# A change to a kernel

A Trainium2 kernel in raw Bass. Each change is traced through the code before it is run; then its result is given, and at the end why.

## The inputs

From the reference program:

~~~python
D_MODEL = 2048
BATCH = 1
SEQ = 256
DEPTH = 1
D_MIX = D_MODEL
D_POOL = D_MIX // 2
POOL_WINDOWS = (2, 4, 8, 16)
N_POOL_GROUPS = len(POOL_WINDOWS)
POOL_GROUP = D_POOL // N_POOL_GROUPS
D_ATTN = D_MIX - D_POOL
HEAD_DIM = 128
N_HEADS = D_ATTN // HEAD_DIM
IDX_HEADS = 16
IDX_DIM = 64
TOPK_MAX = 256
Q_BLOCK = 128
D_FF = 5632
CONV_WIDTH = 3
EPS = 1e-6
D_IN = D_POOL + 3 * D_ATTN + IDX_HEADS * IDX_DIM + IDX_DIM + IDX_HEADS
MOBA_HEADS = 8
MOBA_HEAD_DIM = 128
MOBA_WIDTH = MOBA_HEADS * MOBA_HEAD_DIM
MOBA_BLOCK = 256
MOBA_TOPK = 3
MOBA_Q_CHUNK = 64
PARTIAL_ROPE_DIM = MOBA_HEAD_DIM // 4
MLA_HEADS = 8
MLA_NOPE_DIM = 128
MLA_ROPE_DIM = 64
MLA_V_DIM = 128
MLA_Q_RANK = 512
MLA_KV_RANK = 256
MLA_WIDTH = MLA_HEADS * MLA_V_DIM
MLA_Q_BLOCK = 128
ROPE_THETA = 500000.0
D_FF_2 = -(-8 * D_MODEL // (3 * 256)) * 256
N_BRANCHES = 2
IN_SIZES = (MOBA_WIDTH, MOBA_WIDTH, MOBA_WIDTH, MLA_Q_RANK, MLA_KV_RANK, MLA_ROPE_DIM, N_BRANCHES * D_MODEL)
def setup_inputs(seed=0):
    out = dict(first_inputs(seed))
    for name, value in second_inputs(seed + 1).items():
        if name != "x":
            out[name + "_2"] = value
    return out
def setup_inputs(seed=0):
    import zlib
    import numpy as np
    out = dict(_drawn_inputs(seed))
    spreads = {}
    factors = {'pool_scale': 4.567,
     'q_norm_g': 8.0,
     'k_norm_g': 8.0,
     'ffn_norm_g': 3.956,
     'conv_b': 7.842,
     'attn_norm_2': 8.0,
     'q_norm_2': 8.0,
     'kv_norm_2': 8.0,
     'ffn_norm_2': 4.745,
     'final_norm_2': 2.813}
    for name, (base, spread) in spreads.items():
        noise = np.random.default_rng([zlib.crc32(name.encode()), seed]).standard_normal(out[name].shape)
        drawn = base * np.exp(spread * noise) if base else spread * noise
        out[name] = jnp.asarray(drawn.astype(out[name].dtype))
    for name, factor in factors.items():
        out[name] = (out[name] * factor).astype(out[name].dtype)
    return out
~~~

## The kernel

This version passes the check below. Parts that the changes do not touch are left out, as marked.

~~~python
import concourse.bass as bass
from concourse import mybir
from contextlib import ExitStack
import math
import numpy as np
F32 = mybir.dt.float32
F32R = mybir.dt.float32r
I32 = mybir.dt.int32
ALU = mybir.AluOpType
ACT = mybir.ActivationFunctionType
AX = mybir.AxisListType
P = 128
S = 256
NT = S // P
D = 2048
KT = D // P
CW = 512
KC = 2
KC_KW = 8
RING = 4
LEAD = 3
DFF = 5632
FT = DFF // P
# ... lines 24 to 27 left out
IDX_HEADS, IDX_DIM = 16, 64
KW = IDX_DIM + IDX_HEADS
# ... lines 30 to 38 left out
XT_PIECES = ((0, 1), (1, 2), (2, 4), (4, 8), (8, 12), (12, KT))
# ... lines 40 to 45 left out
def plan():
    groups, first, at, units = [], [], {}, []
    def group(*g):
        first.append(first[-1] + len(groups[-1][3]) if groups else 0)
        groups.append(g)
        return first[-1] + len(g[3])
    def put(n, *step):
        at.setdefault(n, []).append(step)
    whole = list(range(KT // KC))
    def copy_out(n, kind, *dest):
        g, lead = len(groups) - 1, 1
        put(n, "evac", kind, g, *dest)
        if kind != "stage":
# ... lines 59 to 67 left out
        if (name, half) == ("k1", 1):
            put(n + 4, "turn_copy", name, g)
            put(n + 5, "copy2", *dest)
# ... lines 71 to 77 left out
        if name in ("k1", "ka"):
            put(n + lead + (6 if name == "k1" else 8), "copy_k", u, g)
    def attend(a, which, pair):
        put(a, "scores", which, pair)
        put(a + 1, "mask", which)
        put(a + 2, "exp", which)
# ... lines 84 to 88 left out
    def residual(n, g, b, gain, quarters=None):
# ... lines 90 to 96 left out
            put(b + (7 if n < 3 else 3), "split_x", n, gain)
        else:
            put(b + 3, "times_gain", n)
        if n == 3:
            put(b + 5, "rstd")
    for n in range(4):
        put(8 + n, "square0", n)
    put(12, "rstd0")
    for n in range(2):
# ... lines 106 to 113 stand in the diff
    for half in range(2):
        for name, col in (("q1", 1024), ("k1", 2048), ("v1", 3072)):
            b = group("w_in", col + CW * half, CW, whole, "x")
            copy_out(b, "v" if name == "v1" else "stage", name, half)
            if name == "q1" and half == 0:
                for r, n in enumerate(range(12, 20)):
                    put(b + n, "topk", r)
                put(b + 20, "select")
            if name == "v1":
                attend(b + 4 - 6 * half, "one", 2 * half); attend(b + 12 - 6 * half, "one", 2 * half + 1)
    for n in range(2):
        b = group("w_in", CW * n, CW, whole, "x")
        put(b, "evac", "stage", len(groups) - 1)
        put(b + 1, "pool_d", n, len(groups) - 1); put(b + 2, "copy_d", n)
        put(b + 3, "pool_y", n); put(b + 4, "split_pool", n)
    for n in range(4):
        b = group("w_out", CW * n, CW, [0, 1, 4, 5, 6, 7, 2, 3] if n == 0 else whole, "y")
        residual(n, len(groups) - 1, b, G_FFN1, 0)
# ... lines 132 to 136 left out
    for n in range(4):
        b = group("w_down", CW * n, CW, list(range(FT // KC)), "f")
        residual(n, len(groups) - 1, b, G_ATTN2, 1)
    b = group("w_in_2", 3072, 512, whole, "x")
    put(b, "evac", "stage", len(groups) - 1); put(b + 1, "lat_square", "cq", len(groups) - 1)
    put(b + 1, "lat_blocks", "cq", len(groups) - 1)
# ... lines 143 to 146 left out
    put(b, "evac", "ckv", len(groups) - 1); put(b + 1, "lat_square", "ckv", len(groups) - 1)
    put(b + 1, "lat_blocks", "ckv", len(groups) - 1)
    for part in range(4):
        put(b + 2 + part, "move_lat", "ckv", part)
    put(b + 13, "split_lat", "ckv"); put(b + 2, "lat_rstd", "ckv"); put(b + 1, "rope", "kr", len(groups) - 1)
    put(b + 4, "turn_kr"); put(b + 5, "copy_kr")
    for name, col in (("qa", 0), ("ka", 1024), ("va", 2048)):
        b = group("w_in_2", col, CW, whole, "x")
        copy_out(b, "va" if name == "va" else "stage", name, 0)
    attend(b + 7, "moba", 0); attend(b + 15, "moba", 1)
    for n in range(3):
        b = group("w_uq_2", n, CW, [0, 1], "cq")
        copy_out(b, "stage", "qr" if n == 2 else "qn", n)
    for name, col in (("qa", 0), ("ka", 1024), ("va", 2048)):
        b = group("w_in_2", col + CW, CW, whole, "x")
        copy_out(b, "va" if name == "va" else "stage", name, 1)
    gates = [(0, 0), (1, 0), (0, 1), (1, 1), (0, 2), (1, 2), (0, 3), (1, 3)]
    for k, (ab, n) in enumerate(gates):
        if k < 4:
            b = group("w_ukv_2", CW * k, CW, [0], "ckv")
            put(b, "evac", "ukv", len(groups) - 1, k); put(b + 1, "turn_kn", k, len(groups) - 1)
# ... lines 168 to 172 left out
        put(b, "evac", "gate", len(groups) - 1, ab, n)
    for n in range(4):
        b = group("w_branch_a_2", CW * n, CW, [0, 1, 2, 3], "ya")
        put(b, "sigmoid", n); put(b, "mix_a", n, len(groups) - 1)
        b = group("w_branch_b_2", CW * n, CW, [0, 1, 2, 3], "yb")
        put(b, "mix_b", n, len(groups) - 1)
# ... lines 179 to 183 left out
    for n in range(4):
        b = group("w_out_2", CW * n, CW, whole, "m")
        residual(n, len(groups) - 1, b, G_FFN2, 2)
# ... lines 187 to 190 left out
    for n in range(4):
        b = group("w_down_2", CW * n, CW, list(range(FT // KC)), "f")
        if n < 3:
            residual(n, len(groups) - 1, b, None)
    return groups, first, at, units, up1, up2, b
# ... lines 196 to 205 left out
def two_layer_kernel(nc, a, out):
    groups, first, at, units, up1, up2, n_end = plan()
# ... lines 208 to 212 left out
    with ctx:
        def sb(name, shape, dt=F32, c=ctx):
            return c.enter_context(nc.sbuf_tensor(name, shape, dt))
        def sem(name):
            return ctx.enter_context(nc.semaphore(name))
# ... lines 218 to 220 left out
        xT_hi, xT_lo = xT[:, :, 0], xT[:, :, 1]
        w_raw = sb("w_raw", [P, RING, KC, CW])
        w_hi, w_lo = sb("w_hi", [P, RING, KC, CW], F32R), sb("w_lo", [P, RING, KC, CW], F32R)
        stage = sb("stage", [P, 2, NT, CW])
# ... lines 225 to 231 left out
        sumsq, meansq, rstd = sb("sumsq", [P, NT, 4]), sb("meansq", [P, NT]), sb("rstd", [P, NT])
# ... lines 233 to 240 left out
        with ExitStack() as r:
            with ExitStack() as s:
                x_in = sb("x_in", [P, KT, S], F32, s)
            with ExitStack() as s:
                over_y = [sb(f"over_y{k}", [P, 2 * CW], F32, s) for k in range(8)]
            y_hi, y_lo = sb("y_hi", [P, KT, S], F32R, r), sb("y_lo", [P, KT, S], F32R, r)
            with ExitStack() as q:
# ... lines 248 to 253 left out
                kdup = sb("kdup", [P, NT, P], F32, q)
                widx = sb("widx", [P, NT, IDX_HEADS], F32, q)
# ... lines 256 to 292 left out
        rel = half_a.rearrange("p a b -> p (a b)")
        last = stage[:].rearrange("p g t c -> p g (t c)")
        spare = w_raw[:].rearrange("p r k n -> p r (k n)")
        fgain = halves[:].rearrange("p s a b -> p (s a b)")
        acc = [[ctx.enter_context(nc.psum_tensor(f"acc{g}{t}", [P, CW], F32)) for t in range(NT)] for g in range(2)]
        T = [ctx.enter_context(nc.psum_tensor(f"bank{b}", [P, CW], F32)) for b in range(2)]
        pair_banks = ctx.enter_context(nc.psum_tensor("pair_banks", [P, 2, CW], F32))
        T += [pair_banks[:, 0], pair_banks[:, 1]]
        w_loaded = [sem(f"w_loaded{i}") for i in range(RING)]
        w_split_hi, w_split_lo, w_used = sem("w_split_hi"), sem("w_split_lo"), sem("w_used")
        acc_taken = [sem("acc_taken0"), sem("acc_taken1")]
        x_in_loaded = [sem(f"x_in_loaded{n}") for n in range(len(XT_PIECES))]
        x_loaded = [sem(f"x_loaded{n}") for n in range(4)]
        x_first_hi, x_hi_ready, x_lo_ready = sem("x_first_hi"), sem("x_hi_ready"), sem("x_lo_ready")
        w_half_loaded = [sem(f"w_half_loaded{c}") for c in range(2)]
        w_half_hi, w_half_lo = sem("w_half_hi"), sem("w_half_lo")
# ... lines 309 to 315 stand in the diff
        split_full, split_hi, split_lo = sem("split_full"), sem("split_hi"), sem("split_lo")
        copy_full, copy_done = sem("copy_full"), sem("copy_done")
        heads_mean, heads_rstd, heads_scaled, roped = sem("heads_mean"), sem("heads_rstd"), sem("heads_scaled"), sem("roped")
        rel_full, rel_done, isc_added = sem("rel_full"), sem("rel_done"), sem("isc_added")
        scores_full, scores_masked, exp_done = sem("scores_full"), sem("scores_masked"), sem("exp_done")
        lat_mean, lat_rstd = sem("lat_mean"), sem("lat_rstd")
        gates_open = sem("gates_open")
        up_moved = [sem("gate_moved"), sem("value_moved")]
        conv_seeded, conv_done, silu_done = sem("conv_seeded"), sem("conv_done"), sem("silu_done")
        hidden, hidden_hi, f_ready = sem("hidden"), sem("hidden_hi"), sem("f_ready")
        blocks_turned, blocks_moved = sem("blocks_turned"), sem("blocks_moved")
        unit_blocks, unit_moved, k_copied = sem("unit_blocks"), [sem(f"unit_moved{k}") for k in range(4)], sem("k_copied")
        p_blocks, p_moved = sem("p_blocks"), sem("p_moved")
        lat_blocks, lat_high, lat_low = sem("lat_blocks"), sem("lat_high"), sem("lat_low")
        lat_moved = [sem("cq_moved"), sem("ckv_moved")]
        mix_blocks, mix_moved = sem("mix_blocks"), sem("mix_moved")
        mix_high, mix_low = sem("mix_high"), sem("mix_low")
        x_blocks, x_high, x_low = sem("x_blocks"), sem("x_high"), sem("x_low")
        x_moved = sem("x_moved")
        dve_step, pool_step, normalised = sem("dve_step"), sem("pool_step"), sem("normalised")
        normalised_act = sem("normalised_act")
        first_tile_done, last_added, last_squared, last_rstd, before_ready, root_ready = (sem(n) for n in (
            "first_tile_done", "last_added", "last_squared", "last_rstd", "before_ready", "root_ready"))
        flat_stage = [stage[:, k].rearrange("p t c -> p (t c)") for k in range(2)]
# ... lines 340 to 569 left out
        def _(pool):
# ... lines 571 to 574 left out
            def power(n):
                pool.wait_ge(mean_ready, n + 1)
                pool.tensor_tensor(rstd[:], meansq[:], minus_half[:, 0:NT], ALU.pow).then_inc(rstd_ready, 1)
# ... lines 578 to 591 left out
            def on_rope(kind, g):
                pool.wait_ge(acc_taken[g % 2], 2 * (g // 2 + 1))
                pool.wait_ge(tables, 2)
                for t in range(NT):
# ... lines 596 to 611 left out
                    step(pool.tensor_tensor(tmp[0], x1, cs, ALU.mult))
                    step(pool.tensor_tensor(tmp[1], x2, sn, ALU.mult))
                    step(pool.tensor_tensor(tmp[2], x2, cs, ALU.mult))
                    step(pool.tensor_tensor(tmp[3], x1, sn, ALU.mult))
# ... lines 616 to 628 left out
            mine = {"headsq": on_heads, "rstd": on_rstd, "rstd0": on_rstd, "lat_rstd": on_lat, "rope": on_rope}
            for n in range(n_end + 8):
                for step_, *args in at.get(n, []):
                    if step_ in mine:
                        mine[step_](*args)
# ... lines 634 to 640 left out
        def _(pe):
# ... lines 642 to 644 left out
            free = {}
            def wait_bank(*banks):
                for b in banks:
                    if b in free:
                        pe.wait_ge(*free[b])
            def turn(bank, pos, src, part=P):
                if not turned_any:
                    pe.wait_ge(ident_loaded, 16)
                    turned_any.append(True)
                return pe.transpose(T[bank][:, pos:pos + part], src, ident[0:part, 0:part])
            def columns(c, k, width, operand, start, stop, g):
                hi, lo = operand
                slot = chunk.now % RING
                for t in range(NT):
                    o = acc[g][t][:, 0:width]
                    l, m = hi[:, t * P:(t + 1) * P], lo[:, t * P:(t + 1) * P]
# ... lines 661 to 664 left out
            def last_columns(t, c, par, ends):
                slot = (chunk.now + c) % RING
                kt = (FT // KC - RING + c) * KC
                for k in range(KC):
                    h, l = f_hi[:, kt + k, t * P:(t + 1) * P], f_lo[:, kt + k, t * P:(t + 1) * P]
                    pe.matmul(acc[par][t][:], h, w_hi[:, slot, k], start=False, stop=False)
                    pe.matmul(acc[par][t][:], h, w_lo[:, slot, k], start=False, stop=False)
                    last = pe.matmul(acc[par][t][:], l, w_hi[:, slot, k], start=False, stop=ends and k == KC - 1)
                return last
            def first_columns(c):
                slot = chunk.now % RING
                parts = [(0,), (1,)] if c < 2 else [(0, 1)]
                for ks in parts:
# ... lines 678 to 681 left out
                    for k, t in both:
                        pe.matmul(acc[0][t][:], xT_hi[:, KC * c + k, t * P:(t + 1) * P], w_hi[:, slot, k],
                                  start=c == 0 and k == 0, stop=False)
                    pe.wait_ge(x_lo_ready, kts)
                    for k, t in both:
                        pe.matmul(acc[0][t][:], xT_lo[:, KC * c + k, t * P:(t + 1) * P], w_hi[:, slot, k], start=False, stop=False)
                    pe.wait_ge(*((w_half_lo, c + 1) if ks == (0,) else (w_split_lo, c + 1)))
                    for k, t in both:
                        last = pe.matmul(acc[0][t][:], xT_hi[:, KC * c + k, t * P:(t + 1) * P], w_lo[:, slot, k],
                                         start=False, stop=c == KT // KC - 1 and k == KC - 1)
                return last
            def kw_columns(c, g):
                slot = chunk.now % RING
# ... lines 695 to 704 stand in the diff
                    return xT_hi[:, kt], xT_lo[:, kt]
                if kind in ("y", "ya"):
                    return y_hi[:, kt], y_lo[:, kt]
                if kind == "yb":
                    return y_hi[:, 8 + kt], y_lo[:, 8 + kt]
                if kind == "m":
                    return m_hl[:, kt // 4, 0, kt % 4], m_hl[:, kt // 4, 1, kt % 4]
                if kind == "f":
                    return f_hi[:, kt], f_lo[:, kt]
                if kind == "cq":
                    return cqT[:, 0, kt], cqT[:, 1, kt]
                return ckvT[:, 0, kt], ckvT[:, 1, kt]
            def stream(g, width, ks, kind, need=None, table=True):
                if g is None or g >= 2:
                    pe.wait_ge(acc_taken[group.now % 2], 2 * group.turns(2))
                in_turn = ks[:-RING] if g == len(groups) - 1 else ks
# ... lines 721 to 735 left out
                    if table:
                        run(chunk.now - 1)
                if g == len(groups) - 1:
                    for c in range(RING):
                        pe.wait_ge(w_split_lo, chunk.value(c + 1))
                        last = last_columns(0, c, group.now % 2, c == RING - 1)
                    last.then_inc(first_tile_done, 1)
                    for c in range(RING):
# ... lines 744 to 758 stand in the diff
                free[0] = (copy_done, copies.now)
            def four(bank, pick, done, n):
                for cc in range(2):
                    for t in range(NT):
                        last = turn(bank, cc * S + t * P, pick(cc, t))
                last.then_inc(done, 1)
            def turn_copy(name, g):
                pe.wait_ge(heads_scaled, 4)
                for b in range(2):
                    wait_bank(b)
                    four(b, lambda cc, t: stage[:, g % 2, t, (2 * b + cc) * P:(2 * b + cc + 1) * P], copy_full, 1)
                    copies.now += 1
                    free[b] = (copy_done, copies.now)
            def wait_unit(name, half):
                pe.wait_ge(*unit_there([v[0:2] for v in units].index((name, half))))
            def on_rel(u):
# ... lines 775 to 778 left out
                for k in range(nh):
                    h = h0 + k
                    r = IDX_DIM * (h % 2)
                    last = pe.matmul(T[2 + h % 2][:, (k // 2) * nk:(k // 2 + 1) * nk],
                                     qiT[r:r + IDX_DIM, h // 2, blk * P:(blk + 1) * P],
                                     kiT[r:r + IDX_DIM, 0:nk], start=True, stop=True)
                last.then_inc(rel_full, 1)
                rels.now += 1
                free[2] = free[3] = (rel_done, rels.now)
# ... lines 788 to 794 left out
            def on_scores(which, pair):
# ... lines 796 to 817 left out
                free[2] = free[3] = (scores_masked, atts.now)
            def on_pv(which, pair):
# ... lines 820 to 823 left out
                for j in range(2):
                    v = operands(which, pair, j)[2]
                    pe.matmul(T[0][:, j * S:(j + 1) * S].rearrange("p (n s) -> p n s", n=2), v[:, 0],
                              tiles[:, j:3 + 2 * j:2 + j], start=True, stop=False)
                    last = pe.matmul(T[0][:, j * S + P:(j + 1) * S], v[:, 1], tiles[:, 3 + 2 * j], start=False, stop=True)
                last.then_inc(split_full, 1)
                splits.now += 1
                free[0] = (split_lo, splits.now)
            def on_pool_d(n, g):
                pe.wait_ge(const_loaded, 16 * 4)
                wait_bank(0, 1)
                pe.wait_ge(acc_taken[g % 2], 2 * (g // 2 + 1))
                for cc in range(4):
                    o, w = T[cc // 2][:, (cc % 2) * S:(cc % 2 + 1) * S], 2 * n + cc // 2
                    st = stage[:, g % 2, :, cc * P:(cc + 1) * P]
                    pe.matmul(o, st[:, 0], pool_m[:, w, 0:S], start=True, stop=False)
                    last = pe.matmul(o[:, P:S], st[:, 1], pool_m[:, w, S:KEYS], start=False, stop=True)
                    if cc % 2:
                        last.then_inc(copy_full, 1)
                        copies.now += 1
                        free[cc // 2] = (copy_done, copies.now)
            def on_pool_y(n):
# ... lines 846 to 848 left out
                for w in range(2):
                    for dc in range(2):
                        o = T[2 + w][:, dc * S:(dc + 1) * S]
# ... lines 852 to 856 left out
                    free[2 + w] = (split_lo, splits.now)
            def on_turn_kr():
                wait_bank(0)
                roped_n[0] += 1
                pe.wait_ge(roped, roped_n[0])
                turn(0, 0, krd[:, 0])
                turn(0, P, krd[:, 1]).then_inc(copy_full, 1)
                copies.now += 1
                free[0] = (copy_done, copies.now)
            def on_turn_kn(k, g):
                wait_bank(0)
                pe.wait_ge(acc_taken[g % 2], 2 * (g // 2 + 1))
# ... lines 869 to 875 stand in the diff
                for step_, *args in at.get(n, []):
                    if step_ in mine:
                        mine[step_](*args)
            def warm(count):
                for _ in range(count):
                    pe.matmul(acc[1][0][:], y_lo[:, 0, 0:P], y_lo[:, 0:2].rearrange("p k s -> p (k s)"), start=True, stop=True)
            pe.wait_ge(warm_set, 1)
            warm(6)
            def feed_forward(need):
                whole = list(range(KT // KC))
# ... lines 886 to 891 left out
            while g < len(groups):
                name, col, width, ks, kind = groups[g]
# ... lines 894 to 920 left out
        def _(act):
# ... lines 922 to 925 left out
            def split(name, width):
# ... lines 927 to 931 left out
                act.activation(in_slot(w_hi, slot, width), in_slot(w_raw, slot, width), ACT.Copy).then_inc(w_split_hi, 1)
                chunk.now += 1
            def finished(g):
                act.wait_ge(w_used, first[g] + len(groups[g][3]))
            def taken(g):
                return acc_taken[g % 2], 2 * (g // 2 + 1)
            def stage_free(g):
                turned_ = [u + 1 for u, v in enumerate(units) if v[2] < g and v[2] % 2 == g % 2]
                if turned_:
                    act.wait_ge(unit_blocks, turned_[-1])
                    if units[turned_[-1] - 1][0] == "k1":
                        act.wait_ge(k_copied, 1)
            def on_evac(kind, g, *dest):
                finished(g)
                if kind in ("stage", "ckv", "ukv"):
                    stage_free(g)
                name, _, width, _, _ = groups[g]
# ... lines 949 to 951 left out
                for t in range(NT):
                    scale = rstd[:, t:t + 1]
# ... lines 954 to 956 left out
                    src = acc[g % 2][t][:, 0:width]
# ... lines 958 to 963 left out
                    else:
                        o = stage[:, g % 2, t, 0:width]
                    if kind == "ukv":
                        act.activation(vb[:, dest[0] % 2, t].rearrange("p (h e) -> p h e", h=2),
                                       src.rearrange("p (h a e) -> p h a e", h=2, a=2)[:, :, 1], ACT.Copy, scale=scale)
                        o = o.rearrange("p (h a e) -> p h a e", h=2, a=2)[:, :, 0]
                        src = src.rearrange("p (h a e) -> p h a e", h=2, a=2)[:, :, 0]
                    act.activation(o, src, ACT.Copy, scale=scale).then_inc(acc_taken[g % 2], 1)
            def copied(out_, bank, width=CW, scale=1.0):
# ... lines 973 to 984 stand in the diff
                act.wait_ge(gqk_ready, 1)
                for b in range(2):
                    o = k1T[:, 4 * half + 2 * b:4 * half + 2 * b + 2].rearrange("p a b -> p (a b)")
                    copied(o, b, CW, gqk[:])
            def on_copy_k(u, g):
                name, half, _ = units[u]
                act.wait_ge(*unit_there(u))
                if name == "k1":
                    act.wait_ge(gqk_ready, 1)
                if units[u][0:2] == ("ka", 1):
                    act.wait_ge(scores_full, 6)
                for q in range(4):
                    o = k1T[:, 4 * half + q] if name == "k1" else kaT[:, q]
                    last = act.activation(o.rearrange("p (n k) -> p n k", n=2 * 4), turned(keys_turned(u), q), ACT.Copy,
                                          scale=gqk[:] if name == "k1" else HD ** -0.5)
                last.then_inc(k_copied, 1)
            def on_relu(u):
# ... lines 1002 to 1005 left out
                act.activation(rel[:, 0:CW], T[2][:], ACT.Relu)
                act.activation(rel[:, CW:2 * CW], T[3][:], ACT.Relu).then_inc(rel_done, 1)
            def on_exp(which):
# ... lines 1009 to 1022 left out
            def on_copy_kr():
                copies.now += 1
                act.wait_ge(copy_full, copies.now)
                act.activation(krT[:, 0], T[0][:, 0:S], ACT.Copy).then_inc(copy_done, 1)
            def on_copy_kn(k):
                copied(knT[:, k % 2].rearrange("p a b -> p (a b)"), 0)
            def high(outs, bank, gain=None):
# ... lines 1030 to 1032 left out
                for k, o in enumerate(outs):
                    w = CW // n
                    scale = 1.0 if gain is None else cols[:, gain + k:gain + k + 1]
                    last = act.activation(o, T[bank][:, k * w:(k + 1) * w], ACT.Copy, scale=scale)
# ... lines 1037 to 1044 left out
            def on_split_x(n, gain):
                n_x[0] += 1
                act.wait_ge(x_moved, 256 * n_x[0])
                for q in range(4):
                    k = 4 * n + q
                    act.activation(xT_hi[:, k].rearrange("p (n k) -> p n k", n=2 * 4), x_turned(q), ACT.Copy,
# ... lines 1051 to 1055 left out
            def on_split_lat(kind):
                k, nq, _, _, o, gain = latents(kind)
                act.wait_ge(lat_moved[k], 256)
                for q in range(nq):
                    last = act.activation(o[:, 0, q].rearrange("p (n k) -> p n k", n=2 * 4), turned_latent(kind, q), ACT.Copy,
                                          scale=cols[:, gain + q:gain + q + 1])
                last.then_inc(lat_high, 1)
            def on_split_mix(n):
                act.wait_ge(mix_moved, 256 * (n + 1))
                for q in range(4):
                    act.activation(m_hl[:, n, 0, q].rearrange("p (n k) -> p n k", n=2 * 4), turned(flat_half, q),
                                   ACT.Copy).then_inc(mix_high, 1)
            def square(src, k, dest, last_layer=False):
                if n_squared[0]:
                    act.wait_ge(squared, n_squared[0])
                bin_ = T[2 + k][:] if last_layer else junk[:, k * CW:(k + 1) * CW]
                act.activation(bin_[:, 0:src.shape[1]], src, ACT.Square, accum_out=dest).then_inc(squared, 1)
                n_squared[0] += 1
            def on_square(g, n):
                for t in range(NT):
                    act.wait_ge(acc_taken[g % 2], 2 * (g // 2) + t + 1)
                    square(x[:, t, n * CW:(n + 1) * CW], t, sumsq[:, t, n:n + 1], g > G_UP2)
            def on_lat_square(kind, g):
                act.wait_ge(*taken(g))
                k, w = (0, 512) if kind == "cq" else (1, 256)
                for t in range(NT):
                    square(stage[:, g % 2, t, 0:w], t, lsum[:, k, t:t + 1])
# ... lines 1083 to 1085 left out
                    square(x[:, t, n * CW:(n + 1) * CW], t, sumsq[:, t, n:n + 1])
            def on_rstd():
                n_rstd[0] += 1
            def on_angles():
                act.wait_ge(angles, 1)
                act.activation(sin[:], sin[:], ACT.Sin).then_inc(tables, 1)
                act.activation(cos[:], cos[:], ACT.Sin).then_inc(tables, 1)
            def on_sigmoid(n):
                for k in range(2):
# ... lines 1095 to 1101 stand in the diff
                    "lat_square": on_lat_square, "rstd": on_rstd, "sigmoid": on_sigmoid,
                    "square0": on_square0, "rstd0": on_rstd, "angles": on_angles}
            def run(n):
                for step_, *args in at.get(n, []):
                    if step_ in mine:
                        mine[step_](*args)
            def input_high(c):
                if any(lo_ == KC * c for lo_, _ in XT_PIECES):
                    act.wait_ge(x_in_loaded[[lo_ for lo_, _ in XT_PIECES].index(KC * c)], 16)
                for kt in range(KC * c, KC * (c + 1)):
                    act.activation(xT_hi[:, kt], x_in[:, kt], ACT.Copy,
                                   scale=cols[:, G_ATTN1 + kt:G_ATTN1 + kt + 1]).then_inc(x_hi_ready, 1)
            w_begin = weight_view(*groups[0][0:3], 0)[0]
            act.dma_start(w_raw[:, 0, 0], w_begin[:, 0]).then_inc(w_half_loaded[0], 16)
            act.dma_start(w_raw[:, 0, 1], w_begin[:, 1]).then_inc(w_loaded[0], 16)
            for c in range(2):
# ... lines 1118 to 1121 left out
                act.activation(w_hi[:, c, 0], w_raw[:, c, 0], ACT.Copy).then_inc(w_half_hi, 1)
                loads[c].now += 1
                act.wait_ge(w_loaded[c], loads[c].sixteens())
                act.activation(w_hi[:, c, 1], w_raw[:, c, 1], ACT.Copy).then_inc(w_split_hi, 1)
# ... lines 1126 to 1129 left out
            def evacuate(par):
                act.wait_ge(w_used, chunk.value(-LEAD - 1))
                act.wait_ge(rstd_ready, n_rstd[0])
                for t in range(NT):
                    v = stage[:, par].rearrange("p a c -> p (a c)").rearrange("p (q t c) -> p q t c", t=NT, c=P)[:, :, t]
                    act.activation(v, acc[par][t][:].rearrange("p (q c) -> p q c", q=4), ACT.Copy,
                                   scale=rstd[:, t:t + 1]).then_inc(acc_taken[par], 1)
            def seed(half, par, dest, j, base):
# ... lines 1138 to 1140 left out
                for q in range(4):
                    k = CONV_COL + base + q
                    last = act.activation(dest[:, q], stage[:, par].rearrange("p t c -> p (t c)")[:, q * S:(q + 1) * S],
# ... lines 1144 to 1150 left out
            def hidden_high(j):
# ... lines 1152 to 1154 left out
                act.activation(f_hi[:, bass.ds(j * 4, 4)], half_b, ACT.Copy).then_inc(hidden_hi, 1)
            def gate_silu(par):
                act.wait_ge(w_used, chunk.value(-LEAD - 1))
                act.wait_ge(rstd_ready, n_rstd[0])
                for t in range(NT):
                    act.activation(half_a.rearrange("p (t a) b -> p t (a b)", t=NT)[:, t], acc[par][t][:], ACT.Silu,
                                   scale=rstd[:, t:t + 1]).then_inc(acc_taken[par], 1)
            def product_high(j):
                moves.now += 1
                act.wait_ge(blocks_moved, 16 * moves.sixteens())
                act.activation(f_hi[:, bass.ds(j * 4, 4)], half_b, ACT.Copy).then_inc(hidden_hi, 1)
            def feed_forward(layer, g0):
# ... lines 1167 to 1172 left out
                def pair(j):
# ... lines 1174 to 1179 left out
                    for c in range(2 * KT // KC):
# ... lines 1181 to 1195 left out
            while g < len(groups):
# ... lines 1197 to 1200 left out
                name, _, width, ks, _ = groups[g]
# ... lines 1202 to 1215 left out
            for t in range(NT):
# ... lines 1217 to 1220 left out
                act.activation(v, v, ACT.Copy, scale=last_r[:, t:t + 1]).then_inc(normalised_act, 1)
# ... lines 1222 to 1224 left out
        def _(dve):
# ... lines 1226 to 1232 left out
                ins.then_inc(dve_step, 1)
                step_n.now += 1
            def linked():
                dve.wait_ge(dve_step, step_n.value())
            def split(width):
                slot = chunk.now % RING
                chunk.now += 1
                dve.wait_ge(w_split_hi, chunk.value())
                dve.tensor_tensor(in_slot(w_lo, slot, width), in_slot(w_raw, slot, width),
# ... lines 1242 to 1255 stand in the diff
                    st = stage[:, g % 2, t]
                    if step_n.now:
                        linked()
                    link(dve.tensor_tensor(hsq[:], st, st, ALU.mult))
                    linked()
                    link(dve.tensor_reduce(hsum[:, t], hsq[:].rearrange("p (h e) -> p h e", h=4), AX.X, ALU.add))
                linked()
                mul, add = (1.0, HD * EPS) if name == "q1" else (1.0 / HD, EPS)
                dve.tensor_scalar(hmean[:], hsum[:], mul, add, ALU.mult, ALU.add).then_inc(heads_mean, 1)
            def on_headscale(name, g):
                n_heads[0] += 1
                dve.wait_ge(heads_rstd, n_heads[0])
                for t in range(NT):
                    st = stage[:, g % 2, t].rearrange("p (h e) -> p h e", h=4)
                    last = dve.tensor_tensor(st, st, hrstd[:, t].unsqueeze(2).to_broadcast([P, 4, HD]), ALU.mult)
                last.then_inc(heads_scaled, 1)
            def on_isc(u):
# ... lines 1273 to 1276 left out
                for k in range(nh):
                    r = rel[:, (k % 2) * CW + (k // 2) * nk:(k % 2) * CW + (k // 2 + 1) * nk]
                    w = widx[:, blk, h0 + k:h0 + k + 1]
                    if h0 + k == 0:
                        last = dve.tensor_scalar(o, r, w, None, ALU.mult)
                    else:
                        linked()
                        last = dve.scalar_tensor_tensor(o, r, w, o, ALU.mult, ALU.add)
# ... lines 1285 to 1299 left out
            def on_select():
# ... lines 1301 to 1303 left out
                link(dve.tensor_scalar(sel[:], sel[:], 0.5, BIG, ALU.subtract, ALU.mult))
# ... lines 1305 to 1321 left out
            def on_norm(which, pair):
# ... lines 1323 to 1325 left out
                for blk in range(2):
                    nk = P * (blk + 1)
                    v = pbuf[:, blk * S:blk * S + 2 * nk].rearrange("p (j n) -> p j n", j=2)
                    link(dve.tensor_tensor(v, v, pinv[:, 2 * blk:2 * blk + 2].unsqueeze(2).to_broadcast([P, 2, nk]), ALU.mult))
# ... lines 1330 to 1360 left out
            def on_lat_blocks(kind, g):
                _, nq, blocks_, _, _, _ = latents(kind)
                dve.wait_ge(acc_taken[g % 2], 2 * (g // 2 + 1))
# ... lines 1364 to 1384 left out
            def on_blocks(u, g):
# ... lines 1386 to 1391 left out
                else:
                    dve.wait_ge(acc_taken[g % 2], 2 * (g // 2 + 1))
# ... lines 1394 to 1405 left out
            def on_res(g, n):
                finished(g)
                for t in range(NT):
                    v = x[:, t, n * CW:(n + 1) * CW]
                    dve.tensor_tensor(v, acc[g % 2][t][:], v, ALU.add).then_inc(acc_taken[g % 2], 1)
                if g < G_UP2:
                    for t in range(NT):
                        dve.wait_ge(acc_taken[g % 2], 2 * (g // 2) + t + 1)
                        block_turn(flat_stage[0], x[:, t, n * CW:(n + 1) * CW], t).then_inc(x_blocks, 1)
            def mean(sums):
# ... lines 1416 to 1418 left out
                dve.tensor_scalar(meansq[:], meansq[:], 1.0 / D, EPS, ALU.mult, ALU.add).then_inc(mean_ready, 1)
# ... lines 1420 to 1453 left out
            def on_lat_rstd(kind):
# ... lines 1455 to 1458 left out
                dve.tensor_scalar(lmean[:, k], lsum[:, k], by / (512, 256)[k], by * EPS, ALU.mult, ALU.add).then_inc(lat_mean, 1)
            def on_mix_a(n, g):
                finished(g)
                dve.wait_ge(gates_open, n + 1)
                for t in range(NT):
                    v = gate[:, n, 0, t]
                    dve.tensor_tensor(v, acc[g % 2][t][:], v, ALU.mult).then_inc(acc_taken[g % 2], 1)
            def on_mix_b(n, g):
                finished(g)
                for t in range(NT):
                    v = gate[:, n, 1, t]
                    dve.tensor_tensor(v, acc[g % 2][t][:], v, ALU.mult).then_inc(acc_taken[g % 2], 1)
                dve.wait_ge(acc_taken[g % 2], 2 * (g // 2 + 1))
# ... lines 1472 to 1477 left out
            mine = {"evac_kw": on_evac_kw, "headsq": on_headsq, "headscale": on_headscale, "blocks": on_blocks, "isc": on_isc, "topk": on_topk,
# ... lines 1479 to 1486 left out
            def input_low(kts):
                for kt in kts:
                    dve.wait_ge(*((x_first_hi, kt + 1) if kt < KC else (x_hi_ready, kt + 1 - KC)))
                    dve.scalar_tensor_tensor(xT_lo[:, kt], x_in[:, kt], cols[:, G_ATTN1 + kt:G_ATTN1 + kt + 1],
                                             xT_hi[:, kt].bitcast(F32), ALU.mult, ALU.subtract).then_inc(x_lo_ready, 1)
            dve.memset(y_lo[:, 0:2].bitcast(F32), 1.0).then_inc(warm_set, 1)
            dve.memset(minus_half[:], -0.5).then_inc(consts_set, 1)
            def input_first_high(kt):
                dve.wait_ge(x_in_loaded[kt], 16)
                dve.tensor_scalar(xT_hi[:, kt], x_in[:, kt], cols[:, G_ATTN1 + kt:G_ATTN1 + kt + 1], None,
                                  ALU.mult).then_inc(x_first_hi, 1)
# ... lines 1498 to 1517 left out
            dve.tensor_tensor(gqk[:], cols[:, G_Q:G_Q + 1], cols[:, G_K:G_K + 1], ALU.mult).then_inc(gqk_ready, 1)
            def turn_up(half, par):
                ups[half].now += 2
                dve.wait_ge(acc_taken[par], ups[half].value())
                dve.transpose(blocks_at[half], stage[:, par].rearrange("p t c -> p (t c)")).then_inc(blocks_turned, 1)
# ... lines 1523 to 1537 left out
            def multiply():
# ... lines 1539 to 1541 left out
                dve.tensor_tensor(half_b, half_a, half_b, ALU.mult).then_inc(hidden, 1)
# ... lines 1543 to 1547 left out
            def product(par):
# ... lines 1549 to 1555 left out
                dve.sem_inc(acc_taken[par], 2)
            def turn_blocks():
                linked()
                dve.transpose(stage[:, 1].rearrange("p t c -> p (t c)"),
                              stage[:, 0].rearrange("p t c -> p (t c)")).then_inc(blocks_turned, 1)
# ... lines 1561 to 1607 left out
            for t in range(NT):
# ... lines 1609 to 1619 left out
                for u in (x[:, t, 0:CW], v, x[:, t, CW:2 * CW]):
                    dve.tensor_scalar(u, u, r, None, ALU.mult).then_inc(normalised, 1)
# ... lines 1622 to 1655 left out
~~~

## The check

Each version is built for the chip and then run in the instruction-level simulator with its race detector on. The run must end, and the outputs must be finite and agree with the reference within bounds. A version can fail by a data race, a semaphore race, a deadlock, NaN or inf, wrong values, a read of memory that it has not written, or a refusal by the build. The simulator fills memory that was never written with NaN and refuses most reads of bytes that still belong to an earlier tile. The race detector takes semaphore waits and drains, with what follows from them, as order. Queue order serves between TensorE's matmuls and transposes, except in the row-tile case below; on another engine it does not order a compute instruction's write after an earlier compute instruction's read, whatever the distance. It also counts as data races, when nothing orders them, two engines on one PSUM bank and 32-partition quadrant, reads included; two matmuls from different row tiles of one tiling mode into one bank and quadrant; and two Pool instructions in which different Q7 cores both read or both write the same 16 partitions, the cores being counted from each operand's start partition. A wait on an engine's compute instruction covers its earlier compute instructions. Most reads of SBUF or PSUM bytes last written under another tensor's name are refused, padding included.

## Change 1, to the kernel above

~~~diff
--- before.py
+++ after.py
@@ -106,8 +106,8 @@
         b = group("w_in", 4096 + CW * n, CW, whole, "x")
         copy_out(b + (5 if n == 0 else 0), "stage", "qi", n)
     b = group("w_in", 5120, KW, list(range(KT // KC_KW)), "kw")
-    put(b, "copy_kw", len(groups) - 1); put(b + 1, "turn_kw", len(groups) - 1); put(b + 1, "evac_kw")
-    put(b + 3, "turn_ki"); put(b + 4, "copy_ki")
+    put(b, "evac_kw", len(groups) - 1)
+    put(b + 2, "turn_ki", len(groups) - 1); put(b + 3, "copy_ki")
     for k, u in enumerate((0, 2, 3, 1, 4, 5)):
         put(b + 7 + 2 * k, "rel", u); put(b + 8 + 2 * k, "relu", u); put(b + 8 + 2 * k, "isc", u)
     put(b + 19, "load_pool")
@@ -309,7 +309,6 @@
         const_loaded, ident_loaded, gains_loaded, taps_loaded, pool_loaded = (sem(n) for n in (
             "const_loaded", "ident_loaded", "gains_loaded", "taps_loaded", "pool_loaded"))
         fgain_loaded, stored = sem("fgain_loaded"), sem("stored")
-        kw_turned, kw_scaled = sem("kw_turned"), sem("kw_scaled")
         gqk_ready, angles, tables = sem("gqk_ready"), sem("angles"), sem("tables")
         warm_set = sem("warm_set")
         consts_set, squared, mean_ready, rstd_ready = sem("consts_set"), sem("squared"), sem("mean_ready"), sem("rstd_ready")
@@ -695,10 +694,12 @@
                 hi, lo = in_slot(w_hi, slot, KW), in_slot(w_lo, slot, KW)
                 for k in range(KC_KW):
                     kt = c * KC_KW + k
-                    h, l, o = hi[:, k * KW:(k + 1) * KW], lo[:, k * KW:(k + 1) * KW], acc[g][0][0:KW, 0:S]
-                    pe.matmul(o, h, xT_hi[:, kt], start=kt == 0, stop=False)
-                    pe.matmul(o, h, xT_lo[:, kt], start=False, stop=False)
-                    last = pe.matmul(o, l, xT_hi[:, kt], start=False, stop=kt == KT - 1)
+                    h, l = hi[:, k * KW:(k + 1) * KW], lo[:, k * KW:(k + 1) * KW]
+                    for t in range(NT):
+                        o, rows = acc[g][t][:, 0:KW], slice(t * P, (t + 1) * P)
+                        pe.matmul(o, xT_hi[:, kt, rows], h, start=kt == 0, stop=False)
+                        pe.matmul(o, xT_hi[:, kt, rows], l, start=False, stop=False)
+                        last = pe.matmul(o, xT_lo[:, kt, rows], h, start=False, stop=kt == KT - 1)
                 return last
             def stationary(kind, kt):
                 if kind == "x":
@@ -744,15 +745,9 @@
                         last_columns(1, c, group.now % 2, c == RING - 1).then_inc(w_used, 1)
                     chunk.now += RING
                 group.now += 1
-            def turn_kw(g):
+            def turn_ki(g):
                 wait_bank(0)
                 pe.wait_ge(acc_taken[g % 2], 2 * (g // 2 + 1))
-                for t in range(NT):
-                    last = turn(0, t * KW, stage[0:KW, g % 2, 0, t * P:(t + 1) * P], KW)
-                last.then_inc(kw_turned, 1)
-                free[0] = (kw_scaled, NT)
-            def turn_ki():
-                wait_bank(0)
                 turn(0, 0, kdup[:, 0])
                 turn(0, P, kdup[:, 1]).then_inc(copy_full, 1)
                 copies.now += 1
@@ -869,7 +864,7 @@
                 four(0, lambda cc, t: stage[:, g % 2, t, 2 * cc * P:(2 * cc + 1) * P], copy_full, 1)
                 copies.now += 1
                 free[0] = (copy_done, copies.now)
-            mine = {"turn_kw": turn_kw, "turn_ki": turn_ki, "turn_copy": turn_copy, "rel": on_rel, "scores": on_scores,
+            mine = {"turn_ki": turn_ki, "turn_copy": turn_copy, "rel": on_rel, "scores": on_scores,
                     "pv": on_pv, "pool_d": on_pool_d, "pool_y": on_pool_y,
                     "turn_kr": on_turn_kr, "turn_kn": on_turn_kn}
             def run(n):
@@ -973,12 +968,6 @@
                 copies.now += 1
                 act.wait_ge(copy_full, copies.now)
                 act.activation(out_, T[bank][:, 0:width], ACT.Copy, scale=scale).then_inc(copy_done, 1)
-            def on_copy_kw(g):
-                finished(g)
-                stage_free(g)
-                for t in range(NT):
-                    act.activation(stage[0:KW, g % 2, 0, t * P:(t + 1) * P], acc[g % 2][0][0:KW, t * P:(t + 1) * P],
-                                   ACT.Copy).then_inc(acc_taken[g % 2], 1)
             def on_copy_ki():
                 copied(kiT[:], 0, S)
             def on_copy2(name, half):
@@ -1095,7 +1084,7 @@
                     act.wait_ge(acc_taken[k], last_gate[k])
                 v = gate[:, n].rearrange("p a b c -> p (a b c)")
                 act.activation(v, v, ACT.Sigmoid).then_inc(gates_open, 1)
-            mine = {"evac": on_evac, "copy_kw": on_copy_kw, "copy_ki": on_copy_ki, "copy2": on_copy2, "copy_k": on_copy_k, "relu": on_relu, "exp": on_exp,
+            mine = {"evac": on_evac, "copy_ki": on_copy_ki, "copy2": on_copy2, "copy_k": on_copy_k, "relu": on_relu, "exp": on_exp,
                     "copy_d": on_copy_d, "move_p_rest": on_move_p_rest, "copy_kr": on_copy_kr, "copy_kn": on_copy_kn,
                     "split_y": on_split_y, "split_x": on_split_x, "move_x_rest": on_move_x_rest, "move_mix_rest": on_move_mix_rest, "split_pool": on_split_pool,
                     "split_lat": on_split_lat, "split_mix": on_split_mix, "square": on_square,
@@ -1242,14 +1231,14 @@
                                   in_slot(w_hi, slot, width).bitcast(F32), ALU.subtract).then_inc(w_split_lo, 1)
             def finished(g):
                 dve.wait_ge(w_used, first[g] + len(groups[g][3]))
-            def on_evac_kw():
-                dve.wait_ge(kw_turned, 1)
+            def on_evac_kw(g):
+                finished(g)
                 dve.wait_ge(rstd_ready, 1)
                 for t in range(NT):
-                    r, key = rstd[:, t:t + 1], T[0][:, t * KW:t * KW + IDX_DIM]
-                    dve.tensor_scalar(widx[:, t], T[0][:, t * KW + IDX_DIM:(t + 1) * KW], r, 2.0 ** -5, ALU.mult, ALU.mult)
+                    r, key = rstd[:, t:t + 1], acc[g % 2][t][:, 0:IDX_DIM]
+                    dve.tensor_scalar(widx[:, t], acc[g % 2][t][:, IDX_DIM:KW], r, 2.0 ** -5, ALU.mult, ALU.mult)
                     dve.tensor_scalar(kdup[:, t, 0:64], key, r, None, ALU.mult)
-                    dve.tensor_scalar(kdup[:, t, 64:128], key, r, None, ALU.mult).then_inc(kw_scaled, 1)
+                    dve.tensor_scalar(kdup[:, t, 64:128], key, r, None, ALU.mult).then_inc(acc_taken[g % 2], 1)
             def on_headsq(name, g):
                 dve.wait_ge(acc_taken[g % 2], 2 * (g // 2 + 1))
                 for t in range(NT):
~~~

### Trace

1. The diff in order.
   - plan(): `copy_kw`, `turn_kw` and the old `evac_kw` leave. `evac_kw` moves to b with argument g, `turn_ki` to b+2 with g, `copy_ki` to b+3.
   - Semaphores: `kw_turned` and `kw_scaled` are deleted.
   - `kw_columns`: the operands swap roles. Output is `acc[g][t][:, 0:KW]` for t=0,1 instead of `acc[g][0][0:KW, 0:S]`.
   - PE: `turn_kw` is removed. `turn_ki(g)` keeps `wait_bank(0)` and takes over the `acc_taken` wait.
   - PE and ACT `mine` tables lose the two names; `on_copy_kw` is removed, with its stage write and two `acc_taken` increments.
   - DVE `on_evac_kw(g)`: waits `finished(g)` and `rstd_ready`, reads `acc[g % 2][t]`, writes `widx` and `kdup`, increments `acc_taken[g % 2]` once per t.

2. Numbers. If the qi groups are 0 and 1, each has 8 chunks, so b is 8 and 16. That fits `square0` at 8..11, `rstd0` at 12 and the qi0 evacuation at 8+5=13. The kw group is g=2 with 16/8=2 chunks, so b=18. Events: `evac_kw` 18, `turn_ki` 20, `copy_ki` 21, first `rel` 25. Group 3 (q1) spans chunks 18..25 in acc[1]; group 4 (k1) starts at 26 in acc[0].

3. Matmul arithmetic. Stationary `xT_hi[:, kt, rows]` is 128 contraction rows by 128 sequence columns; moving `h` is 128 by 80. The product is [128 sequence, 80], inside a 512-column bank. The three terms are hi·hi, hi·lo and lo·hi, the same set as before. For c=0,k=0: kt=0, rows 0:128 then 128:256. Middle, c=1,k=0: kt=8, both flags false. Last, c=1,k=7: kt=15, slices 560:640, stop true. Both operands are the same F32R tensors as before, and `first_columns` already takes `xT_hi[:, KC * c + k, t * P:(t + 1) * P]` as stationary. The slice form and partition count are legal.

4. Does the start flag of t=1 damage t=0? The Trainium skill's PSUM page says a first matmul clears written bits over the whole 2 KiB bank in its quadrants. `acc[g][t]` is a separate [P, 512] F32 tensor per t, exactly one bank, so each clear falls in its own bank. Within each bank start is true only for the first of its 48 matmuls. No other group is open in acc[0]. The sums survive.

5. Can PE overwrite acc[0][1] before the qi0 evacuation has read it? The bank is newly used by this group. `stream` holds `pe.wait_ge(acc_taken[group.now % 2], 2 * group.turns(2))` for g >= 2, meaning acc_taken[0] >= 2. Those two increments come from the ACT `on_evac` of group 0, one per t, so both banks have been read. Closed.

6. Do the DVE reads follow all PE writes? `finished(g)` waits `w_used` at first[2]+2 = 18. `kw_columns` returns `last`, the t=1 lo·hi matmul at k=7, and a completion wait on it covers all earlier PE work, including bank t=0. PE has moved on to acc[1], different banks. DVE is the only reader of acc[0] then, since the ACT copy is gone. No bank is shared.

7. Operand legality on DVE: each `tensor_scalar` has one PSUM tensor input, F32, starting at column 0 or 64. The pointer scalar `r` is in SBUF, and 2^-5 is an immediate. Outputs are SBUF: widx [128,16] from columns 64:80, kdup halves [128,64] from 0:64. Row p of tile t is sequence t*128+p, matching `rstd[:, t:t + 1]`. The old transpose delivered this same [sequence, KW] layout, so the values keep their meaning.

8. Is acc_taken[0] still unambiguous with a DVE producer between ACT producers? ACT gives 1 and 2. PE waits for 2 before kw matmuls, whose `w_used` gates DVE's 3 and 4. Group 4 waits for 4 before its matmuls, and its evacuator waits for those matmuls before 5 and 6. Each threshold is reached by one particular increment. The total stays two for the group, so later counts `2 * (g // 2 + 1)` hold.

9. Does one increment per t cover three instructions? It is on the last one, `kdup[:, t, 64:128]`. Wait coverage extends to earlier instructions of the engine, so at value 4 both widx writes, all four kdup writes and all reads of both banks are complete. Group 4 may then write acc[0].

10. `turn_ki`: waits acc_taken[0] >= 2*(1+1)=4, then transposes kdup[:, 0] and kdup[:, 1] into T[0] at 0 and 128. Those bytes are F32 written under the name kdup. `free[0]` no longer comes from `kw_scaled`; if bank 0 has no earlier user the wait is empty, which is right, as the old reader of T[0] is gone too. `turn` still waits `ident_loaded` on first use.

11. Is the widx read in `on_isc` still ordered after its write on the same engine? The Trainium skill's VectorE page warns that queue order alone does not make a read-after-write safe. PE passes acc_taken[0] >= 4 before `turn_ki`, hence before `on_rel`. `rel_full` from PE leads to ACT's relu and `rel_done`. The opening of `on_isc` is among the omitted lines, but its read of `rel`, written by ACT, needs that wait, and the diff leaves it alone. The old chain entered through `kw_scaled` at the same PE point.

12. The waits that left with `on_copy_kw`: ACT's `finished(2)` and `stage_free(2)`. Who now protects stage[:, 0] when group 4 evacuates? `stage_free(4)` selects every unit with `v[2] < g` and the same parity, so an earlier qi0 unit is still included. The kw write to stage and its PE reader vanished together, so there is nothing else to protect. Weight-slot reuse on ACT belongs to its splits, not to this step.

13. Copy counters: PE increments `copies` in `turn_ki` at 20, ACT in `copy_ki` at 21. The printed other copy users are `turn_copy` for k1 half 1, pool_d, kr and kn, all tens of chunks later. The pairing stays first with first, and `rel` at 25 follows the kiT copy as before. That wait is in omitted, unaltered lines.

14. Could the wait chain be circular? DVE at 18 needs PE through chunk 17 and rstd, started at 12. PE at 20 needs that DVE step; ACT at 21 needs PE's. Group 3 needs acc_taken[1] = 2 from group 1's evacuation at 16. Each arrow points to an earlier table entry, so no cycle appears. Argument lists match: `turn_ki` and `evac_kw` each receive one g, `copy_ki` none.

15. Does writing kdup and widx one entry earlier meet an old owner of their bytes? x_in is KT*S*4 = 16 KiB, and y_hi, allocated from the same point, is also 16 KiB, so kdup lies beyond x_in. over_y (32 KiB) spans y_hi plus y_lo exactly. The omitted allocations around kdup cannot be checked, but nothing printed overlaps it at chunk 18.

16. Weighing. No fault was found. The riskiest new access is DVE's direct read of acc[0][0] and acc[0][1] with its release of both banks; it is closed before by `dve.wait_ge(w_used, first[g] + len(groups[g][3]))` and after by the `acc_taken` increment on the last kdup write. Residual doubt lies only in omitted lines. The forecast is that the version passes.

Verdict before the run: it passes the check (chance of passing: 93 in 100).

### Result

The version passed the check. It also gave the right result on a Trainium2 chip.

## Why change 1 passed

A near version failed with a data race:

~~~text
RaceCondition: Single-core race (core 0)
READ(kdup) without proper synchronization with prior op WRITE(kdup) which is DVE instruction #53, but this READ is only synchronized with DVE instructions through #48.
Prior Instruction I-12966 : DVE TensorScalarPtr out=[dt.float32@kdup_set:[[256, 128], [1, 64]]] in=[dt.float32@acc00_set:[[512, 128], [1, 64]], dt.float32@rstd_set:[[2, 128], [1, 1]]] op0=AluOpType.mult reverse0=False op1=AluOpType.bypass reverse1=False apply_transpose=False is_tensor_scalar_addr=False is_scalar_tensor_tensor=False is_tensor_tensor_scan=False negate_second_output=False 
[cut]
~~~

From that version to this one:

~~~diff
--- before.py
+++ after.py
@@ -748,4 +748,5 @@
             def turn_ki(g):
                 wait_bank(0)
+                pe.wait_ge(acc_taken[g % 2], 2 * (g // 2 + 1))
                 turn(0, 0, kdup[:, 0])
                 turn(0, P, kdup[:, 1]).then_inc(copy_full, 1)
~~~

The riskiest point is the handoff of `kdup` from DVE to PE. In the old code, `turn_ki` called `wait_bank(0)`, and `turn_kw` had left `free[0] = (kw_scaled, NT)`. That one wait protected both T[0] and `kdup`, because DVE raised `kw_scaled` on the last `kdup` write of each t. The change deletes `turn_kw` and `kw_scaled`, so `wait_bank(0)` no longer says anything about `kdup`.

The version restores the order with `pe.wait_ge(acc_taken[g % 2], 2 * (g // 2 + 1))`. With g=2 that is acc_taken[0] >= 4. Increments 3 and 4 sit on `kdup[:, t, 64:128]` for t=0 and t=1, and by the check's rule a wait also covers the engine's earlier instructions.

The near version lacks only this line. Its message names DVE #53, a write of `kdup` from `acc00`, so t=0, while the read is synchronised only through #48. The reader is cut off; it is likely the transpose of `kdup[:, 0]`. The deciding rule, that a cross-engine read needs proper synchronization with its producer's write, through waits or drains and what follows from them, comes from the message and the check's rules, and the Trainium skill's overview agrees: engines run in parallel and synchronise only through semaphores.

The trace in hindsight. The forecast was right. Step 10 decided it, with step 9: the wait for 4 before the transposes of `kdup`, and the increment on the last of three writes per t. Step 11 also named the old protection through `kw_scaled`. Recounted: 48 matmuls per bank, first[2]+2 = 18, increments 3 and 4, and x_in at 16 KiB all hold.

Steps 11, 12, 13 and 15 lean on left-out lines: the opening of `on_isc`, the order of `units`, the kiT wait, and the allocations around `kdup`. The simulator pass settles those doubts for the check. The correct result on the chip is separate evidence.

To carry over. When a change removes an intermediate PSUM step, check whether the bank's release wait also ordered a different buffer, as `kw_scaled` did for `kdup`, and find the wait that now orders that buffer's reader.
